# A change to a kernel

A Trainium2 kernel in raw Bass. Each change is traced through the code before it is run; then its result is given, and at the end why.

## The inputs

From the reference program:

~~~python
D_MODEL = 1024
BATCH = 1
SEQ = 512
DEPTH = 1
HEAD_DIM = 64
SB_HEADS = 8
SA_HEADS = 8
SA_KV_HEADS = 2
IDX_HEADS = 8
IDX_DIM = 32
TOPK_MAX = 256
Q_BLOCK = 128
D_FF = 4 * D_MODEL
EPS = 1e-6
SB_W = SB_HEADS * HEAD_DIM
SA_QW = SA_HEADS * HEAD_DIM
SA_KVW = SA_KV_HEADS * HEAD_DIM
IDX_QW = IDX_HEADS * IDX_DIM
SPLIT_SIZES = (SB_W, SB_W, SB_W, SA_QW, SA_KVW, SA_KVW, IDX_QW, IDX_DIM, IDX_HEADS, D_MODEL, D_MODEL)
PROJ_W = SB_W * 3 + SA_QW + 2 * SA_KVW + IDX_QW + IDX_DIM + IDX_HEADS + 2 * D_MODEL
kernel_name = "hybrid_stickbreak_dsa_gated_block"
_drawn_inputs = setup_inputs
def setup_inputs(seed: int = 0) -> dict:
    key = jax.random.key(seed)
    ks = jax.random.split(key, 16)
    L = DEPTH
    def nrm(k, shape, fan_in):
        return jax.random.normal(k, shape, jnp.float32) * (fan_in ** -0.5)
    def gain(k, shape):
        return 1.0 + 0.02 * jax.random.normal(k, shape, jnp.float32)
    return {
        "x": jax.random.normal(ks[0], (BATCH, SEQ, D_MODEL), jnp.float32),
        "norm_mix": gain(ks[1], (L, D_MODEL)),
        "w_in": nrm(ks[2], (L, D_MODEL, PROJ_W), D_MODEL),
        "q_norm_sb": gain(ks[3], (L, HEAD_DIM)),
        "k_norm_sb": gain(ks[4], (L, HEAD_DIM)),
        "q_norm_sa": gain(ks[5], (L, HEAD_DIM)),
        "k_norm_sa": gain(ks[6], (L, HEAD_DIM)),
        "w_branch_sb": nrm(ks[7], (L, SB_W, D_MODEL), SB_W),
        "w_branch_sa": nrm(ks[8], (L, SA_QW, D_MODEL), SA_QW),
        "w_out": nrm(ks[9], (L, D_MODEL, D_MODEL), D_MODEL),
        "norm_mlp": gain(ks[10], (L, D_MODEL)),
        "w_ff1": nrm(ks[11], (L, D_MODEL, D_FF), D_MODEL),
        "w_ff2": nrm(ks[12], (L, D_FF, D_MODEL), D_FF),
    }
def setup_inputs(seed=0):
    import zlib
    import numpy as np
    out = dict(_drawn_inputs(seed))
    spreads = {}
    factors = {'q_norm_sb': 8.0, 'k_norm_sb': 8.0, 'q_norm_sa': 8.0, 'k_norm_sa': 8.0, 'norm_mlp': 3.367}
    for name, (base, spread) in spreads.items():
        noise = np.random.default_rng([zlib.crc32(name.encode()), seed]).standard_normal(out[name].shape)
        drawn = base * np.exp(spread * noise) if base else spread * noise
        out[name] = __import__('jax').numpy.asarray(drawn.astype(out[name].dtype))
    for name, factor in factors.items():
        out[name] = (out[name] * factor).astype(out[name].dtype)
    return out
~~~

## The kernel

This version passes the check below. Parts that the changes do not touch are left out, as marked.

~~~python
from contextlib import ExitStack
import concourse.bass as bass
from concourse import mybir
ALU = mybir.AluOpType
ACT = mybir.ActivationFunctionType
AX = mybir.AxisListType
F32 = mybir.dt.float32
F32R = mybir.dt.float32r
I32 = mybir.dt.int32
BF16 = mybir.dt.bfloat16
P = 128
S = 512
# ... lines 13 to 29 left out
GROUPS = [C_KVI, C_QSB, C_KSB, C_QSA, C_VSB]
KVI, QSB, KSB, QSA, VSB = range(5)
SL_PROJ = 0
SL_GATE = SL_PROJ + 2 * len(GROUPS)
SL_BR = SL_GATE + 8
# ... lines 35 to 37 left out
A11, S2, A12, S1, S4, S3, A22 = range(7)
HI = [A11, A12, S1, S2, S3, S4, A22]
PE_TURN = {FG - 2: [A11, S2, A12, S1, S3, S4, A22], FG - 1: [A11, S2, S1, A12, S3, S4, A22]}
LEFT_TURN = {FG - 1: [A11, A12, S2, S1, S3, S4, A22]}
# ... lines 42 to 59 left out
ZCOL = [0, 512, 1024, 896]
ZW = 1280
WARM = (1, 2)
def block_kernel(nc, x, norm_mix, w_in, q_norm_sb, k_norm_sb, q_norm_sa, k_norm_sa,
                 w_branch_sb, w_branch_sa, w_out, norm_mlp, w_ff1, w_ff2, out):
    ctx = ExitStack()
    with ctx:
        def sb(name, shape, dt, where=ctx):
            return where.enter_context(nc.sbuf_tensor(name, shape, dt))
        def sem(name):
            return ctx.enter_context(nc.semaphore(name))
# ... lines 71 to 91 left out
        raw = sb("raw", [P, RAW, SLAB], F32)
# ... lines 93 to 146 left out
        left = {A11: h11, A12: h12, A22: h22, **sum_of}
# ... lines 148 to 154 left out
        right = {A11: b11, S2: t2, A12: b21, S1: t1, S4: b22, S3: t3, A22: t4}
# ... lines 156 to 160 left out
        late_home = {(FG - 2, A22): home4[0], (FG - 1, A11): home4[1], (FG - 1, S2): home3[1], (FG - 1, S1): home4[2],
# ... lines 162 to 181 left out
        in_cut = [(cut_hi[:, j, :], cut_lo[:, j, :]) for j in range(2)]
        o_home = {O_A11: in_cut3, O_S3: in_cut[0], O_A22: [t[:, 0:4 * S] for t in b_flat], O_S2: in_cut3,
                  O_A12: in_cut[1], O_S1: in_cut[0], O_S4: in_cut3}
        tok = [slot(0), slot(1)]
        kw_sb = slot(6)
        lg_flat = lg[:, :, :].rearrange("p a b -> p (a b)")
        q_parts = [t[:, 0:2 * S].rearrange("p (a b) -> p a b", a=2) for t in (sp_hi, sp_lo)]
        k_parts = [slot(3).bitcast(F32R), slot(4).bitcast(F32R)]
        q_in, k_in = gates[:, 8:16, :], slot(5)
        kw_raw = lg[:, 0, 0:320].rearrange("p (k c) -> p k c", k=KD)
        mix_row = lg[0:1, 1, 0:D]
        gain_rows = lg[0:4, 0, 384:512]
        one_row = dist[0:1, 0:P]
        mlp_gain = slot(12, 2)
        kw_both = sp_hi[:, 0:104 * KD].rearrange("p (k c) -> p k c", k=KD)
        kw_hi, kw_gap, kw_lo = kw_both[:, :, 0:40], kw_both[:, :, 40:64], kw_both[:, :, 64:104]
        kw_low = slot(7)
        rel = [lg_flat[:, j * S:(j + 1) * S] for j in range(2)]
        MOFF = [0, 128, 384, 768]
        topmask = [topm[:, MOFF[b]:MOFF[b] + (b + 1) * P] for b in range(TB)]
        weights = [gates[:, a:a + 3, :].rearrange("p a b -> p (a b)")[:, 0:ZW] for a in (8, 11)]
        sa_s = [lg_flat[:, j * S:(j + 1) * S] for j in range(4)]
        ks_hi, ks_lo = sp_hi[:, 0:S], sp_lo[:, 0:S]
        qs_hi = {b: home_lo[:, (b - 2) * S:(b - 1) * S].rearrange("p (r t) -> p r t", r=GQ) for b in (2, 3)}
        qs_lo = {b: t[:, S:2 * S].rearrange("p (r t) -> p r t", r=GQ) for b, t in ((2, sp_hi), (3, sp_lo))}
        sa_bias = [qo_sb[:, 2 * j + 1, :] for j in range(4)]
        pT = [kv_sb[:, j].rearrange("p a b -> p (a b)").rearrange("p (g i r t) -> p g i r t", g=SAKV, i=4, r=2)
              for j in range(2)]
        ps = ctx.enter_context(nc.psum_tensor("ps", [P, 8 * S], F32))
        def bank(j, a=0, b=S):
            return ps[:, j * S + a:j * S + b]
        x_in = [sem(f"x_in{j}") for j in range(TB)]
        x2_in = [sem(f"x2_in{j}") for j in range(TB)]
        mix_row_in = sem("mix_row_in")
        one_row_made = sem("one_row_made")
        mix_spread = sem("mix_spread")
        mlp_gain_in = sem("mlp_gain_in")
        gains_in = sem("gains_in")
        half_in = [sem(f"half_in{j}") for j in range(2)]
        half_hi = sem("half_hi")
        half_cut = sem("half_cut")
# ... lines 223 to 228 stand in the diff
        dve_self = sem("dve_self")
        act_self = sem("act_self")
        ident_done = sem("ident_done")
        const_made = sem("const_made")
        const_cut = sem("const_cut")
        dist_done = sem("dist_done")
        mask0 = sem("mask0")
        gain_t = sem("gain_t")
        gain_ready = sem("gain_ready")
        kw_hi_done = sem("kw_hi_done")
        kw_cut = sem("kw_cut")
        row_sq = sem("row_sq")
        half_sq = sem("half_sq")
        row_ready = sem("row_ready")
        row_scaled = sem("row_scaled")
        nt_done = sem("nt_done")
        nt_hi = sem("nt_hi")
        nt_cut = sem("nt_cut")
        proj_done = sem("proj_done")
        sq_done = sem("sq_done")
        ss_done = sem("ss_done")
        hr_done = sem("hr_done")
        proj_out = sem("proj_out")
        tr_done = sem("tr_done")
        tr_out = sem("tr_out")
        kix_done = sem("kix_done")
        kix_low = sem("kix_low")
        kix_out = sem("kix_out")
        qix_hi = sem("qix_hi")
        ix_stacked = sem("ix_stacked")
        ix_ready = sem("ix_ready")
        wT_done = sem("wT_done")
        w_ready = sem("w_ready")
        rel_done = sem("rel_done")
        relu_done = sem("relu_done")
        score_done = sem("score_done")
        causal_done = sem("causal_done")
        mask_ready = sem("mask_ready")
        z_done = sem("z_done")
        ln_done = sem("ln_done")
        sp_done = sem("sp_done")
# ... lines 270 to 309 left out
        f1_sq = sem("f1_sq")
# ... lines 311 to 315 left out
        r_lo = sem("r_lo")
        prod_done = sem("prod_done")
        drained = sem("drained")
        z_added = sem("z_added")
        z_pool = sem("z_pool")
        y_out = sem("y_out")
        def rows(w, r0, nk, c0, nc_):
            return w[r0:r0 + nk * P, c0:c0 + nc_].rearrange("(k p) c -> p k c", p=P)
        x_d = x[0]
        win, wsb, wsa, wout, wf1, wf2 = w_in[0], w_branch_sb[0], w_branch_sa[0], w_out[0], w_ff1[0], w_ff2[0]
        def slab_source(i):
            if i < SL_GATE:
                g, half = divmod(i - SL_PROJ, 2)
                return [(0, P, 4, rows(win, half * 512, 4, GROUPS[g], 512))]
            if i < SL_BR:
                return [(0, P, 8, rows(win, 0, 8, C_GATE + 256 * (i - SL_GATE), 256))]
            if i < SL_OUT:
                q = i - SL_BR
                c0 = 512 * (q // 2)
                if q % 2 == 0:
                    return [(0, P, 4, rows(wsb, 0, 4, c0, 512))]
                return [(64 * g, 64, 4, wsa[256 * g:256 * g + 256, c0:c0 + 512].rearrange("(r d) c -> d r c", d=HD))
                        for g in range(SAKV)]
            n, half = divmod(i - SL_OUT, 2)
            return [(0, P, 4, rows(wout, half * 512, 4, n * 512, 512))]
        def slab_arrived(i):
            n = sum(len(slab_source(j)) for j in range(i % RAW, i + 1, RAW))
            return raw_in[i % RAW], 16 * n
        def slab_used(i):
            if i < SL_GATE:
                g, half = divmod(i - SL_PROJ, 2)
                return (proj_done, 4 * g + 4) if half or g == 0 else (half_done, g)
            if i < SL_BR:
                return gate_done, 2 * (i - SL_GATE) + 2
            return br_done, 4 * (i - SL_BR) + 4
        def ff_arrived(j, g):
            return raw_in[(SL_FF + j) % RAW], 16 * g + slab_arrived(SL_FF - RAW + j)[1] + 16
        def ff_slab(n, half):
            return cut_hi[:, half, :], cut_lo[:, half, :]
        def prod_end(g, q):
            return 14 * g + 2 * place(PE_TURN, g, q) + 2
# ... lines 357 to 363 stand in the diff
                    nc.scalar.wait_ge(*slab_used(i - CUT))
            w = SLAB // parts
# ... lines 366 to 373 stand in the diff
            if part == parts - 1:
                cut.then_inc(lo_done, 1)
        def stationary_weights(i, k, nk, col, dst, rhs_hi, rhs_lo, start, stop):
            w_hi = cut_slot(i, cut_hi, k, nk)[:, col:col + P]
            w_lo = cut_slot(i, cut_lo, k, nk)[:, col:col + P]
            nc.tensor.matmul(dst, w_hi, rhs_hi, start=start, stop=False)
            nc.tensor.matmul(dst, w_hi, rhs_lo, start=False, stop=False)
            return nc.tensor.matmul(dst, w_lo, rhs_hi, start=False, stop=stop)
        def moving_weights(i, k, dst, l_hi, l_lo, start, stop):
            w_hi, w_lo = cut_slot(i, cut_hi, k, 4), cut_slot(i, cut_lo, k, 4)
            nc.tensor.matmul(dst, l_hi, w_hi, start=start, stop=False)
            nc.tensor.matmul(dst, l_hi, w_lo, start=False, stop=False)
            return nc.tensor.matmul(dst, l_lo, w_hi, start=False, stop=stop)
        def proj_bank(g, m):
            return (0, 1, 6, 7)[m] if g == VSB else m
        def gate_bank(f):
            return 6 if f == 0 or f >= 8 and f % 2 else 7
        def score_bank(n):
            b, r = divmod(n // 2, GQ)
            a = (r * P, r % 2 * 2 * P, 0, 0)[b]
            return bank(n % 2, a, a + (b + 1) * P)
        def sa_head(n):
            r, g = divmod(n % 8, SAKV)
            return GQ * g + r
        block = ctx.enter_context(nc.Block())
        @block.sync
        def _(sp):
            def load(i):
                if i >= RAW:
                    sp.wait_ge(lo_done, i - RAW + 1)
                if i == RAW + 1:
                    sp.wait_ge(half_cut, 2)
                for p0, np_, nk, src in slab_source(i):
                    dst = raw[p0:p0 + np_, i % RAW, :].rearrange("p (k c) -> p k c", k=nk)
                    sp.dma_start(dst, src).then_inc(raw_in[i % RAW], 16)
            sp.dma_start(x_tok[:, 0, :], x_d[0:P, :]).then_inc(x_in[0], 16)
            def load_half(i, hf):
                dst = raw[:, i, :].rearrange("p (k c) -> p k c", k=4)
                sp.dma_start(dst[:, 2 * hf:2 * hf + 2, :], rows(win, 512 * i + 256 * hf, 2, GROUPS[KVI], 512)
                             ).then_inc(raw_in[i] if hf else half_in[i], 16)
            load_half(0, 0)
# ... lines 415 to 420 left out
            for j, g in enumerate((q_norm_sb, k_norm_sb, q_norm_sa, k_norm_sa)):
# ... lines 422 to 495 left out
        def _(pool):
# ... lines 497 to 548 left out
            for n in range(32):
                b, w = n // 8, (n // 8 + 1) * P
                bias = sa_bias[n % 4][:, 0:w]
                if n == 4:
                    for i in range(SL_GATE + 2, SL_GATE + 5):
                        pool.wait_ge(hi_done, i + 1)
                        pool.wait_ge(lo_done, i)
                        pool.tensor_tensor(cut_lo[:, i % CUT, :], raw[:, i % RAW, :], cut_hi[:, i % CUT, :].bitcast(F32),
                                           ALU.subtract).then_inc(lo_done, 1)
                if n >= 4:
                    pool.wait_ge(smax_done, n - 3)
                if n % 8 == 0:
                    if b:
                        pool.wait_ge(mask_ready, b)
                    link(pool.tensor_scalar(bias, dist[:, (3 - b) * P:S], -0.5, None, ALU.mult))
                    pool.tensor_tensor(bias, bias, topmask[b], ALU.add).then_inc(bias_done, 1)
                else:
                    pool.wait_ge(bias_done, n)
                    pool.tensor_scalar(bias, sa_bias[(n - 1) % 4][:, 0:w], 2.0 ** (sa_head(n - 1) - sa_head(n)), None,
                                       ALU.mult).then_inc(bias_done, 1)
            def out_sum_low(q):
                n = O_SUMS.index(q) + 1
                pool.wait_ge(os_hi, n)
                pool.tensor_tensor(o_left[q][1], osum[q], o_left[q][0].bitcast(F32), ALU.subtract).then_inc(os_lo, 1)
            def merge(f):
                pool.wait_ge(br_out, 8 * (f // 4) + 4 + f % 4 + 1)
                pool.tensor_tensor(merged[:, f, :], gates[:, f, :], gates[:, 8 + f, :], ALU.add).then_inc(mg_sum, 1)
            for f in range(4):
                merge(f)
            pool.wait_ge(mg_sum, 4)
            pool.tensor_tensor(osum[O_S3], m11, m21, ALU.subtract).then_inc(os_made, 1)
            for f in range(4, POOL_MERGES):
                merge(f)
            out_sum_low(O_S3)
            pool.wait_ge(mg_sum, POOL_MERGES)
            pool.wait_ge(mg_late, KD - POOL_MERGES)
            pool.tensor_tensor(osum[O_S1], m21, m22, ALU.add).then_inc(os_made, 1)
            out_sum_low(O_S2)
            out_sum_low(O_S1)
            pool.wait_ge(os_made, 3)
            pool.wait_ge(ow_lo, O_CUTS.index(O_A22) + 1)
            pool.tensor_tensor(osum[O_S4], m12, osum[O_S2], ALU.subtract).then_inc(os_made, 1)
            out_sum_low(O_S4)
            for m in range(TB):
                rows_rsqrt(TB + m)
            def left_low(g, q):
                pool.wait_ge(l_hi, 7 * g + HI.index(q) + 1)
                return pool.tensor_tensor(left_lo[:, q], left[q], left_hi[:, q].bitcast(F32), ALU.subtract).then_inc(l_lo, 1)
            def left_parts(g, first=False):
# ... lines 598 to 606 stand in the diff
                pool.tensor_tensor(sum_of[S3], h11, h21, ALU.subtract).then_inc(s_made, 1)
                pool.wait_ge(s_made, 4 * g + 2)
                pool.tensor_tensor(sum_of[S4], h12, sum_of[S2], ALU.subtract).then_inc(s_made, 1)
                for q in (A12, S1, S4, S3, A22):
                    left_low(g, q)
            left_parts(0, first=True)
            with pool.Fori(1, FG - 1) as g:
                left_parts(g)
            def left_parts_last(g):
                pool.wait_ge(l_lo, 7 * g)
                pool.wait_ge(s_made, 4 * g)
                pool.wait_ge(f1_sq, 4 * g + 3)
                left_low(g, A11)
                pool.tensor_tensor(sum_of[S3], h11, h21, ALU.subtract).then_inc(s_made, 1)
                pool.wait_ge(f1_sq, 4 * g + 4)
                pool.tensor_tensor(sum_of[S1], h21, h22, ALU.add).then_inc(s_made, 1)
                pool.wait_ge(s_made, 4 * g + 2)
                pool.tensor_tensor(sum_of[S2], sum_of[S1], h11, ALU.subtract).then_inc(s_made, 1)
                left_low(g, A12)
                left_low(g, S2)
                left_low(g, S1)
                pool.wait_ge(s_made, 4 * g + 3)
                pool.tensor_tensor(sum_of[S4], h12, sum_of[S2], ALU.subtract).then_inc(s_made, 1)
                for q in (S3, S4, A22):
                    left_low(g, q)
            left_parts_last(FG - 1)
            for v, q in enumerate((S4, A22)):
                m, n = PART[q]
                for t in range(2):
                    pool.wait_ge(drained, prod_end(FG - 1, S3 if (q, t) == (A22, 1) else S2) - 1 + t)
                    part = xres[:, m + t, n * 512:(n + 1) * 512]
                    pool.tensor_tensor(part, part, zsum[t], ALU.add).then_inc(z_pool, 1)
        @block.scalar
        def _(act):
            A = nc.scalar.activation
            def norm_square(m, src, junk):
                A(junk, src, ACT.Square, accum_out=row_ss[:, m:m + 1]).then_inc(row_sq, 1)
            def norm_hi(u, dst):
                m, hf = divmod(u % 8, 2)
                act.wait_ge(nt_done, u + 1)
                A(dst[:, 4 * hf:4 * hf + 4, m * P:(m + 1) * P],
# ... lines 648 to 657 left out
            for m in range(TB):
# ... lines 659 to 666 left out
                elif m == 1:
# ... lines 668 to 670 left out
                    act_cut(0, 1, 2)
                    act_half(1)
                    act.wait_ge(raw_in[1], 16)
                    act_cut(1, 1, 2)
# ... lines 675 to 712 left out
            def index_relus(part, cut=None):
                for u in range(4 * part, 4 * part + 4):
# ... lines 715 to 719 left out
                    if cut is not None:
                        act_cut(cut, u % 4, 4)
            for g in range(5):
# ... lines 723 to 732 left out
                if g == KVI:
                    act_half(2)
                    act_cut(2, 1, 2)
                elif g != KSB:
                    act_cut(2 * g + 2)
# ... lines 738 to 747 left out
                if g < VSB:
                    act_cut(2 * g + 3)
# ... lines 750 to 772 left out
                A(gates[:, f, :], gates[:, f, :], ACT.Exp, scale=-1.0).then_inc(gsb_ready if f < 8 else gsa_ready, 1)
            for c in range(SBH // 2):
                if c:
                    act_cut(SL_GATE + 1 + c)
                decay(2 * c)
                log_of_decay(2 * c)
                decay(2 * c + 1)
                if c:
                    gate_out(2 * c)
                log_of_decay(2 * c + 1)
                if c == 0:
                    act_cut(SL_GATE + 1)
                    gate_out(0)
                if c:
                    act.wait_ge(av_done, c)
                for h in (2 * c, 2 * c + 1):
                    act.wait_ge(tri_done, h + 1)
                    A(weights[h % 2], zset(h), ACT.Exp).then_inc(a_done, 1)
                gate_out(2 * c + 1)
            for n in range(32 + 2):
                if n < 32:
                    w, j = (n // 8 + 1) * P, n % 4
                    act.wait_ge(smax_done, n + 1)
                    A(sa_s[j][:, 0:w], sa_s[j][:, 0:w], ACT.Exp, bias=snmax[:, j:j + 1], scale=-1.0,
                      accum_out=sum_p[:, j:j + 1]).then_inc(p_done, 1)
                if n >= 2:
                    q = n - 2
                    b, u = q // 8, q // 4
                    act.wait_ge(pt_done, q + 1)
                    if q == 0:
                        act.wait_ge(av_done, 4)
                    if u >= 2:
                        act.wait_ge(pv_done, u - 1)
                    A(pT[u % 2][:, q % 2, 0:b + 1, q % 4 // 2, :],
                      bank(2 + q % 2, 0, (b + 1) * P).rearrange("p (a b) -> p a b", b=P), ACT.Copy).then_inc(pt_out, 1)
                    if q % 4 == 0 and q:
                        if q == 28:
                            act.wait_ge(s_done, 32)
                        gate_out(7 + q // 4)
                if n == 3:
                    A(ks_hi, k_sa[:, :], ACT.Copy).then_inc(split_hi, 1)
                if n in (6, 7):
# ... lines 815 to 821 stand in the diff
                    gate_sigmoid(7 + n // 4)
            act.wait_ge(pv_done, 8)
            act.wait_ge(pt_out, 32)
            act.wait_ge(osb_out, 4)
            for c in range(8):
                if c == 4:
                    act.wait_ge(osa_out, 8)
                A(b_hi[:, c, :], (oT_sb if c < 4 else qT_sa)[:, c % 4, :], ACT.Copy).then_inc(o_hi, 1)
            gate_out(15)
            gate_sigmoid(15)
            act_cut(SL_BR + 1)
            def out_weight_high(q):
                A(o_home[q][0], o_right[q], ACT.Copy).then_inc(ow_hi, 1)
            def out_sum_high(q):
                act.wait_ge(os_made, {O_S3: 1, O_S1: 2, O_S2: 3, O_S4: 4}[q])
                A(o_left[q][0], osum[q], ACT.Copy).then_inc(os_hi, 1)
            def merged_high(f):
                if f < POOL_MERGES:
                    act.wait_ge(mg_sum, f + 1)
                else:
                    act.wait_ge(mg_late, f - POOL_MERGES + 1)
                t = new if f < 4 else slice(0, S)
                A(a_hi[:, f, t], merged[:, f, t], ACT.Copy).then_inc(mg_hi, 1)
            act.wait_ge(*slab_arrived(SL_OUT))
            out_weight_high(O_A11)
            act_cut(SL_BR + 2)
            act_cut(SL_BR + 3)
            for f in range(4):
                merged_high(f)
            act.wait_ge(ot_made, 2)
            act.wait_ge(br_done, 12)
            out_weight_high(O_S3)
            out_sum_high(O_S3)
            merged_high(4)
            merged_high(5)
            act.wait_ge(ot_made, 4)
            act.wait_ge(br_done, 16)
            out_weight_high(O_A22)
            merged_high(6)
            merged_high(7)
            act.wait_ge(op_done, out_end(O_A11))
            out_weight_high(O_S2)
            out_sum_high(O_S2)
            act.wait_ge(*slab_arrived(SL_OUT + 1))
            out_weight_high(O_A12)
            out_sum_high(O_S1)
            act.wait_ge(op_done, out_end(O_S3))
            out_weight_high(O_S1)
            act.wait_ge(ow_lo, O_CUTS.index(O_S2) + 1)
            out_sum_high(O_S4)
            act.wait_ge(op_done, out_end(O_S2))
            out_weight_high(O_S4)
            def f_high(n, half):
                act.wait_ge(*ff_arrived(half, n))
                A(ff_slab(n, half)[0], raw_f[half], ACT.Copy).then_inc(f_hi, 1)
            def second_square(m):
                act.wait_ge(wo_out, TILE_DONE[m])
                act.wait_ge(row_sq, TB + m)
                if m == 0:
                    act.wait_ge(os_lo, O_SUMS.index(O_S2) + 1)
                norm_square(TB + m, xres[:, m, :], slot(14, 2))
            second_square(0)
            second_square(1)
            act.wait_ge(op_done, out_end(O_S1))
            f_high(0, 0)
            norm_hi(8, b_hi)
            norm_hi(9, b_hi)
            act.wait_ge(op_done, out_end(O_A12))
            f_high(0, 1)
            norm_hi(10, b_hi)
            norm_hi(11, b_hi)
            second_square(2)
            second_square(3)
            for u in range(12, 16):
                norm_hi(u, b_hi)
            def ff1_bank(c, first):
                return bank(2) if first and c == 2 else bank(6 + c % 2)
            def relu(n, c, first=False):
                act.wait_ge(f1_done, 4 * n + c + 1)
                if not first:
                    act.wait_ge(s_made, 4 * (n - 1) + (3 if c % 2 == 0 else 4))
                    act.wait_ge(l_lo, 7 * (n - 1) + (1 if c % 2 == 0 else 7))
                A(hid[:, c, :], ff1_bank(c, first), ACT.Relu).then_inc(f1_relu, 1)
# ... lines 905 to 911 stand in the diff
                    act.wait_ge(prod_done, prod_end(n - 1, q))
                A(left_hi[:, q], left[q], ACT.Copy).then_inc(l_hi, 1)
            q_made = {S1: 1, S2: 2, S3: 3, S4: 4}
            last_made = {S3: 1, S1: 2, S2: 3, S4: 4}
            t_turn = {S1: 1, S3: 2, S2: 3, A22: 4}
            home_of = {A11: (-1, S1), S2: (-1, A22), A12: (-1, S3), S1: (0, A11), S4: (0, S2), S3: (0, A12), A22: (0, S4)}
            def right_high(g, q, first=False):
                if q in (A11, A12, S4):
                    act.wait_ge(*ff_arrived(2 if q == A11 else 3, g))
                else:
                    act.wait_ge(t_made, 4 * g + t_turn[q])
                if first and q in (A11, A12):
                    act.wait_ge(f1_done, 2)
                elif isinstance(g, int) and (g, q) in ((FG - 2, A22), (FG - 1, A11)):
                    act.wait_ge(f1_done, 4 * (FG - 1) + 2)
                elif isinstance(g, int) and (g, q) in ((FG - 1, S1), (FG - 1, A12)):
                    act.wait_ge(f1_done, 4 * (FG - 1) + 4)
                elif isinstance(g, int) and g == FG - 1:
                    act.wait_ge(prod_done, prod_end(FG - 2, {S2: S1, S3: S3, S4: S4, A22: A22}[q]))
                elif not (first and q == S2):
                    back, user = home_of[q]
                    act.wait_ge(prod_done, prod_end(g + back, user))
                A(home_at(g, q)[0], right[q], ACT.Copy).then_inc(r_hi, 1)
            relu(0, 0, first=True)
            relu(0, 1, first=True)
# ... lines 937 to 944 stand in the diff
                    left_high(g, q, first)
                right_high(g, A12, first)
                act.wait_ge(f1_done, 4 * g + 4)
                f_high(g + 1, 1)
                relu(g + 1, 0)
                for q in (S3, S4, A22):
                    left_high(g, q, first)
                right_high(g, S1)
                right_high(g, S4)
                relu(g + 1, 1)
            def act_round_end(g):
                act.wait_ge(f1_done, 4 * (g + 1) + 2)
                f_high(g + 2, 0)
                right_high(g, S3)
                relu(g + 1, 2)
                right_high(g, A22)
                right_high(g + 1, A11)
                relu(g + 1, 3)
                left_high(g + 1, A11)
            def act_last_end(g):
                right_high(g, S3)
                right_high(g, A22)
                right_high(g + 1, A11)
                relu(g + 1, 2)
                left_high(g + 1, A11)
                right_high(g + 1, S2)
                relu(g + 1, 3)
                right_high(g + 1, S1)
                left_high(g + 1, A12)
                right_high(g + 1, A12)
                left_high(g + 1, S1)
                right_high(g + 1, S3)
                left_high(g + 1, S2)
                left_high(g + 1, S3)
                right_high(g + 1, S4)
                left_high(g + 1, S4)
                left_high(g + 1, A22)
                right_high(g + 1, A22)
            act_round(0, first=True)
            act_round_end(0)
            with act.Fori(1, FG - 2) as g:
# ... lines 986 to 990 left out
        def _(dve):
# ... lines 992 to 1033 left out
            dve_cut(0, 1, 2)
            dve_half(1)
            dve_cut(1, 1, 2)
# ... lines 1037 to 1055 left out
            def topk(n):
                for _ in range(n):
                    next(steps, None)
# ... lines 1059 to 1085 left out
            def index_scores(part, cut=None):
                for u in range(4 * part, 4 * part + 4):
# ... lines 1088 to 1096 left out
                    if cut is not None:
                        dve_cut(cut, u % 4, 4)
            for g in range(5):
# ... lines 1100 to 1105 left out
                if g == QSB:
                    for m in range(TB):
# ... lines 1108 to 1111 left out
                        if m == 1:
                            dve_cut(2 * KVI + 3)
# ... lines 1114 to 1117 left out
                if g == KVI:
                    dve_half(2)
                    dve_cut(2, 1, 2)
                elif g != KSB:
                    dve_cut(2 * g + 2)
                if g < 4:
# ... lines 1124 to 1136 left out
                    for m in range(2 if g in (KVI, KSB) else 0, TB):
# ... lines 1138 to 1143 left out
                        if g >= KSB:
                            topk(2 if g == QSA else 1)
                        head_scaled(4 * g + m)
                else:
                    for m in range(TB):
                        dve.wait_ge(proj_done, 16 + m + 1)
                        V.tensor_copy(v_sb[:, m, :], bank(proj_bank(VSB, m))).then_inc(proj_out, 1)
                        topk((1, 1, 4, 0)[m])
                if g in (KSB, QSA):
                    dve_cut(2 * g + 3)
                if g in (KSB, QSA):
                    topk(4)
# ... lines 1156 to 1158 left out
                buf = lg[:, h % 2, :]
                dve.wait_ge(ln_done, h + 1)
                link(V.scalar_tensor_tensor(out=buf, in0=zset(h), scalar=0.0, in1=buf, op0=ALU.max, op1=ALU.add))
                for j in (2, 1):
                    here, after = buf[:, ZCOL[j] + P:ZCOL[j] + (4 - j) * P], buf[:, ZCOL[j + 1]:ZCOL[j + 1] + (3 - j) * P]
                    link(V.tensor_tensor(here, here, after, ALU.add))
            def softplus_cut(h):
                buf = lg[:, h % 2, :]
                if h >= 1:
                    dve.wait_ge(tri_done, h)
                link(V.tensor_copy(sp_hi[:, :], buf))
                V.tensor_tensor(sp_lo[:, :], buf, sp_hi[:, :].bitcast(F32), ALU.subtract).then_inc(sp_done, 1)
            def sa_values_out(u):
                b, rp = divmod(u, 2)
                dve.wait_ge(pv_done, u + 1)
                V.tensor_copy(qT_sa[:, 2 * rp:2 * rp + 2, b * P:(b + 1) * P],
                              bank(4 + u % 2, 0, 2 * P).rearrange("p (a b) -> p a b", a=2)).then_inc(osa_out, 1)
            def sa_logits(n):
                w, j = (n // 8 + 1) * P, n % 4
                dve.wait_ge(s_done, 8 if n < 8 else n // 4 * 4 + 4 if n < 16 else n + 1)
                dve.wait_ge(bias_done, n + 1)
                dve.wait_ge(tri_done, 7 if n < 2 else 8)
                if n >= 4:
                    dve.wait_ge(pt_done, n - 3)
                V.tensor_tensor_reduce(out=sa_s[j][:, 0:w], in0=score_bank(n), in1=sa_bias[j][:, 0:w],
                                       scale=-1.0, scalar=3.0e38, op0=ALU.add, op1=ALU.min,
                                       accum_out=snmax[:, j:j + 1]).then_inc(smax_done, 1)
            def pair_out(c):
                dve.wait_ge(av_done, c + 1)
                V.tensor_copy(oT_sb[:, c, :], bank(6)).then_inc(osb_out, 1)
            for c in range(SBH // 2):
                softplus(2 * c)
                softplus_cut(2 * c)
                softplus(2 * c + 1)
                topk(1 if c == 0 else 0)
                softplus_cut(2 * c + 1)
                if c == 0:
                    dve_cut(SL_GATE + 1)
                if c:
                    pair_out(c - 1)
                if c == 3:
# ... lines 1200 to 1205 stand in the diff
                q = n - 2
                w, j = (q // 8 + 1) * P, q % 4
                dve.wait_ge(p_done, q + 1)
                link(V.reciprocal(rcp_l[:, j:j + 1], sum_p[:, j:j + 1]))
# ... lines 1210 to 1220 stand in the diff
                if n in (7, 9):
                    b = (n - 3) // 2
                    dve.wait_ge(split_hi, b)
                    V.tensor_tensor(qs_lo[b], qT_sa[:, :, b * P:(b + 1) * P], qs_hi[b].bitcast(F32),
                                    ALU.subtract).then_inc(split_lo, 1)
                if n >= 8 and n % 4 == 0:
                    sa_values_out(n // 4 - 2)
            sa_values_out(7)
            for c in range(8):
                dve.wait_ge(o_hi, c + 1)
                V.tensor_tensor(b_lo[:, c, :], (oT_sb if c < 4 else qT_sa)[:, c % 4, :],
                                b_hi[:, c, :].bitcast(F32), ALU.subtract).then_inc(o_cut, 1)
            def out_weight_low(q):
                dve.wait_ge(ow_hi, O_CUTS.index(q) + 1)
                hi, lo = o_home[q]
                V.tensor_tensor(lo, o_right[q], hi.bitcast(F32), ALU.subtract).then_inc(ow_lo, 1)
            def gated(q, j):
                f = 8 * (q % 2) + 4 * (q // 2) + j
                dve.wait_ge(br_done, 4 * q + j + 1)
                V.tensor_tensor(gates[:, f, :], bank(4 * (q % 2) + j), gates[:, f, :], ALU.mult).then_inc(br_out, 1)
            def merged_low(f):
                t = new if f < 4 else slice(0, S)
                dve.wait_ge(mg_hi, f + 1)
                V.tensor_tensor(a_lo[:, f, t], merged[:, f, t], a_hi[:, f, t].bitcast(F32), ALU.subtract).then_inc(mg_cut, 1)
            def late_merge(f):
                dve.wait_ge(br_out, 16)
                V.tensor_tensor(merged[:, f, :], gates[:, f, :], gates[:, 8 + f, :], ALU.add).then_inc(mg_late, 1)
            dve_cut(SL_BR + 1)
            out_weight_low(O_A11)
            dve_cut(SL_BR + 2)
            dve.wait_ge(gsb_ready, 8)
            for j in range(4):
                gated(0, j)
            dve.wait_ge(*slab_arrived(SL_OUT + 2))
            V.tensor_tensor(wt1, w12, w11, ALU.subtract).then_inc(ot_made, 1)
            dve_cut(SL_BR + 3)
            dve.wait_ge(gsa_ready, 4)
            for j in range(4):
                gated(1, j)
            for j in range(3):
                gated(2, j)
# ... lines 1262 to 1289 left out
            def add_to_x(q, t):
# ... lines 1291 to 1295 left out
                elif q != O_S4 and q != O_A22:
# ... lines 1297 to 1340 left out
            def square(n, c, first=False):
                dve.wait_ge(f1_relu, 4 * n + c + 1)
                V.scalar_tensor_tensor(out=hid[:, c, :], in0=ff1_bank(c, first), scalar=0.0, in1=hid[:, c, :],
                                       op0=ALU.max, op1=ALU.mult).then_inc(f1_sq, 1)
# ... lines 1345 to 1369 left out
            BANK = {A11: 0, A12: 0, S2: 2, S3: 2, A22: 2, S1: 4, S4: 4}
            WROTE = {A11: (-1, S2), S2: (0, A11), A12: (-1, A12), S1: (-1, S3), S4: (-1, S4), S3: (0, S1), A22: (-1, A22)}
            def drain(g, q, first=False, last=False):
                back, wrote = WROTE[q]
                for t in range(2):
                    dve.wait_ge(prod_done, prod_end(g, q) - 1 + t)
                    if last and q == S1:
                        dve.wait_ge(z_added, t + 1)
                    elif last and q in (S4, A22):
                        dve.wait_ge(z_pool, (0 if q == S4 else 2) + t + 1)
                    elif not (first and back):
                        dve.wait_ge(drained, prod_end(g + back, wrote) - 1 + t)
                    src = bank(BANK[q] + t)
                    if q in (A11, S2):
                        if first and q == A11:
# ... lines 1385 to 1387 left out
                    else:
                        m, n = PART[q]
                        part = xres[:, m + t, n * 512:(n + 1) * 512]
                        if last and q == S3 and t == 1:
                            half = xres[:, 3, 256:512]
                            V.tensor_tensor(half, src[:, 256:512], half, ALU.add)
                        if last and q == A22 and t == 1:
# ... lines 1395 to 1412 left out
            right_low(0, A11)
            square(0, 3)
            def dve_round(g, first=False):
# ... lines 1416 to 1418 left out
                drain(g, A11, first)
# ... lines 1420 to 1428 left out
            def dve_round_end(g, first=False):
# ... lines 1430 to 1436 left out
                right_low(g + 1, A11)
                square(g + 1, 3)
                drain(g, A22, first)
            def dve_late(g):
# ... lines 1441 to 1444 left out
                drain(g, A11)
# ... lines 1446 to 1454 left out
                right_low(g + 1, A11)
# ... lines 1456 to 1468 left out
            def dve_last(g):
                drain(g, A11)
# ... lines 1471 to 1474 left out
                drain(g, S1, last=True)
                drain(g, A12)
                drain(g, S3, last=True)
                drain(g, S4, last=True)
                drain(g, A22, last=True)
# ... lines 1480 to 1488 left out
        def _(pe):
# ... lines 1490 to 1512 left out
            def first_tile():
                def part(half, k, x_part, w_part, stop=False):
                    return T.matmul(bank(0), x_part[:, 4 * half + k, 0:P], cut_slot(half, w_part, k, 4),
                                    start=(half, k) == (0, 0) and x_part is a_hi and w_part is cut_hi, stop=stop)
# ... lines 1517 to 1527 left out
                pe.wait_ge(hi_done, 1)
# ... lines 1529 to 1537 left out
                for k in range(4):
                    if k == 2:
                        pe.wait_ge(hi_done, 2)
# ... lines 1541 to 1548 left out
            def project_part(g, half, m, between=None):
                for k in range(4):
# ... lines 1551 to 1555 left out
                    if between is not None:
                        between(k)
                return mm
            def project(g, half, index=False):
# ... lines 1560 to 1563 left out
                for m in range(3 if g == VSB and half else TB):
# ... lines 1565 to 1575 left out
                    elif m == TB - 1:
# ... lines 1577 to 1624 left out
            def zt(h, i, t0=None):
                t0 = i if t0 is None else t0
# ... lines 1627 to 1640 left out
            def sum_later(h):
                pe.wait_ge(sp_done, h + 1)
                for i in range(4):
                    for j in range(i, min(i + 2, 4)):
                        a, last = ZCOL[j], j == min(i + 1, 3)
# ... lines 1646 to 1652 left out
                        T.matmul(zt(h, i, j), with_r, sp_lo[:, a:a + (4 - j) * P],
                                 start=False, stop=last, skip_group_check=True)
# ... lines 1655 to 1668 left out
            def gate(f, k0=0, k1=KD):
                i = SL_GATE + f // 2
                if k0 == 0:
# ... lines 1672 to 1674 left out
                    elif f < 9:
                        pe.wait_ge(gate_exp, f)
                    elif f == 9:
# ... lines 1678 to 1685 left out
            def sa_scores(first, count=1):
                if first:
                    pe.wait_ge(smax_done, 2 * first)
                for pair in range(first, first + count):
# ... lines 1690 to 1695 left out
                    if b >= 2:
                        pe.wait_ge(split_lo, b)
                        for q_part, k_part in ((qs_hi[b], ks_hi), (qs_hi[b], ks_lo), (qs_lo[b], ks_hi)):
                            for g in range(SAKV):
                                p = slice(64 * g, 64 * g + 64)
                                mm = T.matmul(bank(g, 0, w), q_part[p, r, :], k_part[p, 0:w],
                                              start=q_part is qs_hi[b] and k_part is ks_hi, stop=q_part is qs_lo[b])
                                if q_part is qs_lo[b]:
# ... lines 1704 to 1743 left out
            for pair in range(16):
# ... lines 1745 to 1750 left out
                if pair < 14:
                    if pair in (2, 4):
                        sa_scores(pair + 2, 2)
                    elif pair >= 6:
# ... lines 1755 to 1777 left out
            def out_product(q, turned=None):
# ... lines 1779 to 1786 left out
                for t in range(2):
                    if q == O_A12:
                        pe.wait_ge(br_out, 16)
                    elif opens:
# ... lines 1791 to 1800 left out
                    if turned is not None:
# ... lines 1802 to 1804 left out
            def ff1_part(n, c, a, b, into=None):
                w_hi, w_lo = ff_slab(n, c // 2)
                dst = bank(6 + c % 2 if into is None else into, a, b)
# ... lines 1808 to 1813 left out
            def ff1(n, c, a=0):
                if c % 2 == 0:
                    pe.wait_ge(f_lo, 2 * n + c // 2 + 1)
                pe.wait_ge(f1_sq, 4 * n + c - 1)
                ff1_part(n, c, a, S).then_inc(f1_done, 1)
            BANK = {A11: 0, A12: 0, S2: 2, S3: 2, A22: 2, S1: 4, S4: 4}
            BEFORE = {A11: (-1, A12), S2: (-1, A22), S1: (-1, S4), A12: (0, A11), S4: (0, S1), S3: (0, S2), A22: (0, S3)}
            def product(g, q, first=False, halves=False):
# ... lines 1822 to 1824 left out
                opens = q in (A11, S2, S1, S3)
                back, before = BEFORE[q]
                for t in range(2):
                    if not (first and back):
                        pe.wait_ge(drained, prod_end(g + back, before) - 1 + t)
                    for a, b in ((0, 256), (256, S)) if halves and t else ((0, S),):
# ... lines 1831 to 1852 left out
            def pe_round(g, first=False):
                ff1(g + 1, 0)
                product(g, A11, first)
# ... lines 1856 to 1869 left out
            product(g, A11)
# ... lines 1871 to 1878 left out
            for q in PE_TURN[g + 1]:
                product(g + 1, q, halves=(q == A22))
# ... lines 1881 to 1883 left out
def kernel(**inputs):
# ... lines 1885 to 1894 left out
    for i, (shape, dtype) in enumerate(_OUTS):
# ... lines 1896 to 1901 left out
~~~

## The check

Each version is built for the chip and then run in the instruction-level simulator with its race detector on. The run must end, and the outputs must be finite and agree with the reference within bounds. A version can fail by a data race, a semaphore race, a deadlock, NaN or inf, wrong values, a read of memory that it has not written, or a refusal by the build. The simulator fills memory that was never written with NaN and refuses most reads of bytes that still belong to an earlier tile.

## Change 1, to the kernel above

~~~diff
--- before.py
+++ after.py
@@ -223,6 +223,7 @@
         kw_in = sem("kw_in")
         raw_in = [sem(f"raw_in{j}") for j in range(RAW)]
         hi_done = sem("hi_done")
+        part_hi = sem("part_hi")
         lo_done = sem("lo_done")
         half_done = sem("half_done")
         pool_self = sem("pool_self")
@@ -357,7 +358,7 @@
         def cut_slot(i, part, k, nk):
             w = SLAB // nk
             return part[:, i % CUT, k * w:(k + 1) * w]
-        def act_cut(i, part=0, parts=1):
+        def act_cut(i, part=0, parts=1, first_half=False):
             if part == 0:
                 nc.scalar.wait_ge(*slab_arrived(i))
                 if i >= CUT:
@@ -366,8 +367,13 @@
             cut = nc.scalar.activation(cut_slot(i, cut_hi, part, parts), raw[:, i % RAW, part * w:(part + 1) * w], ACT.Copy)
             if part == parts - 1:
                 cut.then_inc(hi_done, 1)
-        def dve_cut(i, part=0, parts=1):
-            nc.vector.wait_ge(hi_done, i + 1)
+            elif first_half:
+                cut.then_inc(part_hi, 1)
+        def dve_cut(i, part=0, parts=1, halves=None):
+            if halves is not None and 2 * part < parts:
+                nc.vector.wait_ge(part_hi, halves + 1)
+            else:
+                nc.vector.wait_ge(hi_done, i + 1)
             w = SLAB // parts
             cut = nc.vector.tensor_tensor(cut_slot(i, cut_lo, part, parts), raw[:, i % RAW, part * w:(part + 1) * w],
                                           cut_slot(i, cut_hi, part, parts).bitcast(F32), ALU.subtract)
@@ -598,9 +604,12 @@
                 if not first:
                     pool.wait_ge(l_lo, 7 * g)
                     pool.wait_ge(s_made, 4 * g)
+                if first:
+                    left_low(g, A11)
                 pool.wait_ge(f1_sq, 4 * g + 4)
                 pool.tensor_tensor(sum_of[S1], h21, h22, ALU.add).then_inc(s_made, 1)
-                left_low(g, A11)
+                if not first:
+                    left_low(g, A11)
                 pool.wait_ge(s_made, 4 * g + 1)
                 pool.tensor_tensor(sum_of[S2], sum_of[S1], h11, ALU.subtract).then_inc(s_made, 1)
                 left_low(g, S2)
@@ -815,7 +824,7 @@
                     b = n - 4
                     A(qs_hi[b], qT_sa[:, :, b * P:(b + 1) * P], ACT.Copy).then_inc(split_hi, 1)
                 if n % 8 in (2, 4) and n < 32:
-                    act_cut(SL_GATE + 5 + n // 8, n % 8 // 2 - 1, 2)
+                    act_cut(SL_GATE + 5 + n // 8, n % 8 // 2 - 1, 2, first_half=True)
                 if n % 4 == 1 and n < 32:
                     gate_sigmoid(n // 4)
                 if n % 4 == 3 and n >= 7:
@@ -905,7 +914,7 @@
             def left_high(n, q, first=False):
                 last = isinstance(n, int) and n == FG - 1
                 if q in (A11, A12, A22):
-                    act.wait_ge(f1_sq, 4 * n + (3 if last and q == A11 else 4))
+                    act.wait_ge(f1_sq, 4 * n + (3 if (first or last) and q == A11 else 4))
                 else:
                     act.wait_ge(s_made, 4 * n + (last_made if last else q_made)[q])
                 if not first:
@@ -937,8 +946,8 @@
             f_high(1, 0)
             relu(0, 2, first=True)
             right_high(0, A11, first=True)
+            left_high(0, A11, first=True)
             relu(0, 3, first=True)
-            left_high(0, A11, first=True)
             def act_round(g, first=False):
                 right_high(g, S2, first)
                 for q in (A12, S1, S2):
@@ -1200,6 +1209,7 @@
                     sa_logits(0)
                     sa_logits(1)
                 topk((7, 7, 6, 0)[c])
+            QUARTERS = {a + k: (h, k) for h, a in enumerate((5, 12, 20)) for k in range(4)}
             for n in range(2, 32 + 2):
                 if n == 4:
                     pair_out(3)
@@ -1210,11 +1220,14 @@
                 V.tensor_scalar(sa_s[j][:, 0:w], sa_s[j][:, 0:w], rcp_l[:, j:j + 1], None, ALU.mult).then_inc(pn_done, 1)
                 if n < 32:
                     sa_logits(n)
-                topk(1 if n in (8, 11, 12, 16, 17) else 0 if n < 20 else 60)
-                if n in (5, 7) or n % 8 in (5, 6) and 8 < n < 32:
+                topk(1 if n in (8, 11, 16, 17, 19) else 0 if n < 20 else 60)
+                if n in QUARTERS:
+                    h, part = QUARTERS[n]
                     if n == 5:
                         dve.wait_ge(lo_done, SL_GATE + 5)
-                    dve_cut(SL_GATE + 5 + n // 8, int(n % 8 > 5), 2)
+                    dve_cut(SL_GATE + 5 + h, part, 4, halves=h)
+                elif n in (29, 30):
+                    dve_cut(SL_GATE + 8, n - 29, 2, halves=3)
                 if n == 4:
                     dve.wait_ge(split_hi, 1)
                     V.tensor_tensor(ks_lo, k_sa[:, :], ks_hi.bitcast(F32), ALU.subtract).then_inc(split_lo, 1)
~~~

### Trace

1. Hunks in order.
 - New semaphore `part_hi`.
 - `act_cut` gains `first_half`: a non-final part increments `part_hi`.
 - `dve_cut` gains `halves`: parts with `2 * part < parts` wait on `part_hi` at `halves + 1`, others on `hi_done`. Buffers: `cut_hi`, `cut_lo`, `raw`.
 - Pool `left_parts`: with `first`, `left_low(g, A11)` moves ahead of the `f1_sq` wait.
 - The sparse-loop `act_cut` passes `first_half=True`.
 - `left_high`: the A11 wait becomes `f1_sq` 3 for `first`.
 - ACT: `left_high(0, A11)` moves ahead of `relu(0, 3)`.
 - DVE: table `QUARTERS`; slabs SL_GATE+5, +6, +7 are cut in quarters, +8 in halves; one `topk` step moves from n = 12 to n = 19.

2. `part_hi` counting. ACT calls come at n = 2, 4, 10, 12, 18, 20, 26, 28, with slab `SL_GATE + 5 + n // 8` and part `n % 8 // 2 - 1`. Part 0 falls at 2, 10, 18, 26 and increments `part_hi` to 1, 2, 3, 4. Part 1 increments `hi_done`. Other `act_cut` calls with two or four parts leave `first_half` False. ACT is the only incrementer and a strict FIFO, and there is one increment per slab. No value can be met by a different increment.

3. `QUARTERS` expands to 5..8 → h 0, 12..15 → h 1, 20..23 → h 2. Parts 0 and 1 wait for `part_hi` h+1, parts 2 and 3 for `hi_done` at SL_GATE+6+h. ACT part 0 of 2 covers columns 0 to SLAB/2, which is quarters 0 and 1 exactly. At n = 29 part 0 of 2 waits for `part_hi` 4, and n = 30 waits for `hi_done`. Every `cut_hi` byte read is covered by its wait, and all four quarters of `cut_lo` are written. The dtype and the bitcast are unchanged, so the operands stay legal.

4. Can the earlier write to `cut_lo` hit a slot still read by PE? ACT waits `slab_used(i - CUT)` before part 0, and `part_hi` is attached to that activation. DVE inherits PE's completion through it, as it did through `hi_done`. The `raw` arrival wait is inherited the same way. Closed.

5. `lo_done` order. Pool raises it for slabs SL_GATE+2..+4 to SL_GATE+5, and DVE still executes `dve.wait_ge(lo_done, SL_GATE + 5)` at n == 5. DVE increments only with `part == parts - 1`: n = 8, 15, 23, 30, where before it was 7, 14, 22, 30. The total and the order are the same, and `load` sees one increment per slab.

6. Can the new DVE waits deadlock against ACT?
 - n = 5 needs ACT n = 2, whose `pt_done` 1 is served by `pn_done` from DVE n = 2, 3.
 - n = 7 needs ACT n = 4: `pt_done` 3 is pair 1, so `pn_done` 4 from DVE n = 5 at most.
 - n = 12 needs ACT n = 10: pair 4, so `pn_done` 10 from DVE n = 11.
 - n = 14 needs ACT n = 12: pair 5, DVE n = 13.
 - n = 20 needs ACT n = 18: pair 8, `pn_done` 18 from DVE n = 19.
 - n = 22 needs ACT n = 20: pair 9, DVE n = 21.
 - n = 29 and 30 need ACT n = 26 and 28: pairs 12 and 13, DVE n = 27 and 29; DVE issues `pn_done` before its cut.
 Each producer depends on earlier DVE work.

7. Does the later `lo_done` starve PE's gates? Gate 10 uses slab +5 and bank 7, the bank of gate 8, which is emptied by `gate_out(8)` at ACT n = 6 after `pt_done` 5. So gate 10 cannot complete its bank hand-over before pair 2's transposes. DVE n = 8 needs `s_done` 12, from `sa_scores(4, 2)` at pair 2. The place of gate 10 inside the pair loop is left out. The drain schedule, `gate_out(10)` at `pt_done` 13, suits a gate around pairs 4 and 5. Gate 12 needs `gate_out(10)`, pair 6 or later, while DVE n = 15 needs scores issued at pair 4. Gate 14 needs `gate_out(12)`, pair 10, while n = 23 needs scores issued at pair 9. The last two close; the first rests on unseen placement but shows no cycle.

8. Does moving the `topk` step hold back a mask? Pool needs `mask_ready` 2 for n = 16, and `sa_logits(16)` precedes DVE's own `topk` at n = 16. In-loop steps before that fall from three (8, 11, 12) to two (8, 11). The visible calls before the loop number 2 + 8 + 6 + 8 + 1 + 20 = 45. A hang needs the second mask to finish exactly on the lost step. The generator `steps` is left out; with blocks in order, block 2's 384 columns would be finished far earlier than block 3's. `mask_ready` 3 is needed at n = 24, and n = 20 onward runs 60 steps each, so that one closes. No printed line shows a cycle.

9. ACT `left_high(0, A11)` before `relu(0, 3)`. It waits `f1_sq` 3, which is `square(0, 2)`, which waits `f1_relu` 3 from `relu(0, 2)`, already issued. The DVE print has `right_low(0, A11)` before `square(0, 3)`; that waits on `right_high(0, A11)`, issued before `left_high`. Nothing ahead needs `relu(0, 3)`. No deadlock.

10. Is h11 complete at three squares? The last round of the passing version reads the same `left[A11]` with `f1_sq` at 4n+3, both in ACT and in Pool's `left_low(g, A11)`, and its `relu(g + 1, 3)` comes after that `left_high`. Pool there also forms h11 - h21 at 4g+3. The mapping of `hid` does not depend on the round, so h11 lies within chunks 0 to 2, which neither `relu(0, 3)` nor `square(0, 3)` writes. No data race on it.

11. Could `left_hi` or `left_lo` for A11 overlap memory still in use between the third and fourth square? `f1_sq` 3 already implies PE has finished `ff1(0, 2)`, and PE matmuls complete in program order, so every output product has finished. DVE's work up to `square(0, 2)` and ACT's up to `relu(0, 2)` are done too. Remaining concurrent work includes `ff1(0, 3)`, `right_low(0, A11)` and `square(0, 3)`. The last round runs the matching ff1 and square beside the same A11 writes. `right_low` writes right parts, and those coexist with left parts for `product`. The allocation lines are left out, but no overlap follows.

12. Pool's moved `left_low(0, A11)` waits `l_hi` 1, and `HI.index(A11)` is 0, so the count fits. That activation followed `f1_sq` 3, so Pool's read of h11 is ordered transitively. The `l_lo` and `s_made` sequences keep their values: A11 was the first `l_lo` before, and S1 is still the first `s_made`. For register rounds `first` is False and the order is as before. S1 still waits `f1_sq` 4.

13. Weighing. Ordering, counts and values close. The riskiest new access is DVE's early read of quarters 0 and 1, closed by `cut.then_inc(part_hi, 1)` on the half that covers them. The residual doubts are the unseen `steps` generator (a deadlock if one step short) and gate 10's place in the pair loop. The forecast is that the version passes.

Verdict before the run: it passes the check (chance of passing: 86 in 100).

### Result

The version passed the check.

## Why change 1 passed

A near version failed with a data race:

~~~text
RaceCondition: Single-core race (core 0)
READ(raw) without proper synchronization with prior op WRITE(raw) that updates raw_in0 to 80, but this READ only waited on raw_in0 >= 64. The prior op is SDMA packets on HWDGE queue of SP (qSPDynamicHW) engines 0,1,2,3,4,5,6,7,8,9,10,11,12,13,14,15 (#47 on engine 0).
Prior Instruction I-115 :  SP DMACopy wait:S[lo_done]>=13 out=[dt.float32@raw_set:[[8192, 128], [256, 8], [1, 256]]] in=[dt.float32@in_w_in_dram_set+4136:[[4648, 128], [594944, 8], [1, 256]]] queue=qSPDynamicHW mode=Copy oob_is_err=True cce_op=AluOpType.bypass single_packet=False ant_dge_precooked=True  update:S[raw_in0]+=16
[cut]
~~~

From that version to this one:

~~~diff
--- before.py
+++ after.py
@@ -359,5 +359,5 @@
             w = SLAB // nk
             return part[:, i % CUT, k * w:(k + 1) * w]
-        def act_cut(i, part=0, parts=1):
+        def act_cut(i, part=0, parts=1, first_half=False):
             if part == 0:
                 nc.scalar.wait_ge(*slab_arrived(i))
@@ -366,5 +366,8 @@
             w = SLAB // parts
             cut = nc.scalar.activation(cut_slot(i, cut_hi, part, parts), raw[:, i % RAW, part * w:(part + 1) * w], ACT.Copy)
-            cut.then_inc(hi_done if part == parts - 1 else part_hi, 1)
+            if part == parts - 1:
+                cut.then_inc(hi_done, 1)
+            elif first_half:
+                cut.then_inc(part_hi, 1)
         def dve_cut(i, part=0, parts=1, halves=None):
             if halves is not None and 2 * part < parts:
@@ -822,5 +825,5 @@
                     A(qs_hi[b], qT_sa[:, :, b * P:(b + 1) * P], ACT.Copy).then_inc(split_hi, 1)
                 if n % 8 in (2, 4) and n < 32:
-                    act_cut(SL_GATE + 5 + n // 8, n % 8 // 2 - 1, 2)
+                    act_cut(SL_GATE + 5 + n // 8, n % 8 // 2 - 1, 2, first_half=True)
                 if n % 4 == 1 and n < 32:
                     gate_sigmoid(n // 4)
~~~

The weak place is what `part_hi` counts. `dve_cut` trusts `nc.vector.wait_ge(part_hi, halves + 1)` to mean that ACT has copied the first half of slab `SL_GATE + 5 + halves`. That holds only if nothing else raises the semaphore. The guard is `elif first_half: cut.then_inc(part_hi, 1)`, with `first_half=True` passed at one call alone, in the loop over the 32 pairs of a head and a query block: four increments, at n = 2, 10, 18, 26.

The near version had `cut.then_inc(hi_done if part == parts - 1 else part_hi, 1)`. There every non-final part counted, including the quarters of `act_cut(cut, u % 4, 4)` when a cut is given, long before this loop. Each such part put `part_hi` ahead of the count of half slabs that DVE waits for, so the wait could let DVE through early.

The message fits: a READ of `raw` had waited only for `raw_in0 >= 64`, while the load that brings `raw_in0` to 80 was still unordered with it. The message does not print the reader; likely it is an early `dve_cut`, whose only knowledge of the load comes through ACT's `slab_arrived` wait. The rule comes from the code and the message: DVE inherits the arrival from the ACT copy of that very slab, not from a copy of an earlier one.

The trace in hindsight. The forecast was right. Step 2 decided it: it noted that other multi-part `act_cut` calls leave `first_half` False and counted one increment per slab; step 3 matched quarters 0 and 1 to the first half. Recounted, `part_hi` reaches 1 to 4 and the final DVE parts fall at n = 8, 15, 23, 30, as stated. Step 7 rested on the unseen place of gate 10, step 8 on the unseen `steps` generator, and steps 10 and 11 on left-out allocations of `hid` and the left parts. The pass settles, for the simulator, the doubts about a deadlock in steps 7 and 8 and about overlap in steps 10 and 11; it says nothing about the chip.

To carry over. When a new semaphore counts partial work inside a shared helper, list every call that can raise it and check that the waiter's value can be reached only by the part whose bytes it reads.
